# A change to a kernel

A Trainium2 kernel in Tile for eight cores. Each change is traced through the code before it is run; then its result is given, and at the end why.

## The reference

~~~python
import jax, jax.numpy as jnp
from jax import lax
import numpy as np
D_MODEL = 1024
BATCH = 1
SEQ = 1024
DEPTH = 1
CHUNK = 64
Q_BLOCK = 128
SB_HEADS = 8
SB_HEAD_DIM = 64
SB_WIDTH = SB_HEADS * SB_HEAD_DIM
HG_HEADS = 4
HG_HEAD_DIM = 128
HG_WIDTH = HG_HEADS * HG_HEAD_DIM
N_BRANCH = 2
D_FF = 4 * D_MODEL
IN_COLS = 3 * SB_WIDTH + 4 * HG_WIDTH + N_BRANCH * D_MODEL
EPS = 1e-6
kernel_name = "hybrid_stickbreak_hgrn2_gated_merge"
def rmsnorm(x, g):
    xf = x.astype(jnp.float32)
    y = xf * lax.rsqrt(jnp.mean(xf * xf, axis=-1, keepdims=True) + EPS)
    return y * g.astype(jnp.float32)
def split_heads(t, n_heads):
    b, s, w = t.shape
    return t.reshape(b, s, n_heads, w // n_heads).transpose(0, 2, 1, 3)
def merge_heads(t):
    b, h, s, d = t.shape
    return t.transpose(0, 2, 1, 3).reshape(b, s, h * d)
def stick_breaking_attention(q, k, v):
    b, h, s, dh = q.shape
    nb = s // Q_BLOCK
    scale = dh ** -0.5
    qb = q.reshape(b, h, nb, Q_BLOCK, dh).transpose(2, 0, 1, 3, 4)
    kpos = jnp.arange(s)
    def block(args):
        qi, i = args
        qpos = i * Q_BLOCK + jnp.arange(Q_BLOCK)
        z = jnp.einsum('bhqd,bhkd->bhqk', qi, k) * scale
        mask = kpos[None, :] < qpos[:, None]
        log_beta = jax.nn.log_sigmoid(z)
        log_rem = jnp.where(mask, log_beta - z, 0.0)
        between = lax.cumsum(log_rem, axis=3, reverse=True) - log_rem
        w = jnp.where(mask, jnp.exp(log_beta + between), 0.0)
        return jnp.einsum('bhqk,bhkd->bhqd', w, v)
    out = lax.map(block, (qb, jnp.arange(nb)))
    return out.transpose(1, 2, 0, 3, 4).reshape(b, h, s, dh)
def hgrn2_chunkwise(q, k, v, log_f):
    b, h, s, dk = q.shape
    dv = v.shape[-1]
    nc = s // CHUNK
    def to_chunks(t):
        return t.reshape(b, h, nc, CHUNK, t.shape[-1]).transpose(2, 0, 1, 3, 4)
    qc, kc, vc, gc = to_chunks(q), to_chunks(k), to_chunks(v), to_chunks(log_f)
    causal = jnp.arange(CHUNK)[:, None] >= jnp.arange(CHUNK)[None, :]
    def step(state, inp):
        qi, ki, vi, gi = inp
        bcum = jnp.cumsum(gi, axis=2)
        diff = bcum[:, :, :, None, :] - bcum[:, :, None, :, :]
        decay = jnp.exp(jnp.where(causal[:, :, None], diff, -jnp.inf))
        scores = jnp.einsum('bhtd,bhsd,bhtsd->bhts', qi, ki, decay)
        o = jnp.einsum('bhts,bhse->bhte', scores, vi) \
            + jnp.einsum('bhtd,bhde->bhte', qi * jnp.exp(bcum), state)
        b_last = bcum[:, :, -1:, :]
        k_dec = ki * jnp.exp(b_last - bcum)
        state = jnp.exp(b_last[:, :, 0, :])[..., None] * state \
            + jnp.einsum('bhsd,bhse->bhde', k_dec, vi)
        return state, o
    s0 = jnp.zeros((b, h, dk, dv), jnp.float32)
    _, o = lax.scan(step, s0, (qc, kc, vc, gc))
    return o.transpose(1, 2, 0, 3, 4).reshape(b, h, s, dv)
def hybrid_layer(x, layer, norm1_g, w_in, b_gate, lb_logits, hg_norm_g, w_o_sb, w_o_hg, w_out,
                 norm2_g, w_ff1, w_ff2):
    f32 = jnp.float32
    xn = rmsnorm(x, norm1_g[layer])
    u = xn @ w_in[layer].astype(f32)
    c = np.cumsum([SB_WIDTH, SB_WIDTH, SB_WIDTH, HG_WIDTH, HG_WIDTH, HG_WIDTH, HG_WIDTH, D_MODEL])
    q_sb, k_sb, v_sb, f_raw, i_hg, q_hg, g_hg, gate_sb, gate_hg = jnp.split(u, list(c), axis=-1)
    o_sb = stick_breaking_attention(split_heads(q_sb, SB_HEADS), split_heads(k_sb, SB_HEADS),
                                    split_heads(v_sb, SB_HEADS))
    o_sb = merge_heads(o_sb)
    lb_all = jnp.cumsum(jax.nn.softmax(lb_logits.astype(f32), axis=0), axis=0)
    lb = lb_all[layer]
    sig = jax.nn.sigmoid(f_raw)
    f = lb + (1.0 - lb) * sig
    log_f = jnp.log(f)
    k_hg = (1.0 - lb) * jax.nn.sigmoid(-f_raw)
    o_hg = hgrn2_chunkwise(split_heads(jax.nn.silu(q_hg), HG_HEADS), split_heads(k_hg, HG_HEADS),
                           split_heads(i_hg, HG_HEADS), split_heads(log_f, HG_HEADS))
    o_hg = rmsnorm(o_hg, hg_norm_g[layer].reshape(HG_HEADS, 1, HG_HEAD_DIM))
    o_hg = merge_heads(o_hg) * jax.nn.silu(g_hg)
    bg = b_gate[layer].astype(f32)
    g_a = jax.nn.sigmoid(gate_sb + bg[:D_MODEL])
    g_b = jax.nn.sigmoid(gate_hg + bg[D_MODEL:])
    merged = g_a * (o_sb @ w_o_sb[layer].astype(f32)) + g_b * (o_hg @ w_o_hg[layer].astype(f32))
    h = x.astype(f32) + merged @ w_out[layer].astype(f32)
    hn = rmsnorm(h, norm2_g[layer])
    a = jnp.square(jax.nn.relu(hn @ w_ff1[layer].astype(f32)))
    h = h + a @ w_ff2[layer].astype(f32)
    return h
def setup_float32(seed: int = 0) -> dict:
    key = jax.random.key(0)
    ks = jax.random.split(key, 14)
    f32 = jnp.float32
    def nrm(k, shape, fan_in):
        return jax.random.normal(k, shape, f32) * (fan_in ** -0.5)
    return {
        "x": jax.random.normal(ks[0], (BATCH, SEQ, D_MODEL), f32),
        "norm1_g": 1.0 + 0.05 * jax.random.normal(ks[1], (DEPTH, D_MODEL), f32),
        "w_in": nrm(ks[2], (DEPTH, D_MODEL, IN_COLS), D_MODEL),
        "b_gate": 0.05 * jax.random.normal(ks[3], (DEPTH, N_BRANCH * D_MODEL), f32),
        "lb_logits": 0.5 * jax.random.normal(ks[4], (DEPTH + 1, HG_WIDTH), f32),
        "hg_norm_g": 1.0 + 0.05 * jax.random.normal(ks[5], (DEPTH, HG_WIDTH), f32),
        "w_o_sb": nrm(ks[6], (DEPTH, SB_WIDTH, D_MODEL), SB_WIDTH),
        "w_o_hg": nrm(ks[7], (DEPTH, HG_WIDTH, D_MODEL), HG_WIDTH),
        "w_out": nrm(ks[8], (DEPTH, D_MODEL, D_MODEL), D_MODEL),
        "norm2_g": 1.0 + 0.05 * jax.random.normal(ks[9], (DEPTH, D_MODEL), f32),
        "w_ff1": nrm(ks[10], (DEPTH, D_MODEL, D_FF), D_MODEL),
        "w_ff2": nrm(ks[11], (DEPTH, D_FF, D_MODEL), D_FF),
        "final_g": 1.0 + 0.05 * jax.random.normal(ks[12], (D_MODEL,), f32),
    }
def reference_float32(x, norm1_g, w_in, b_gate, lb_logits, hg_norm_g, w_o_sb, w_o_hg, w_out,
              norm2_g, w_ff1, w_ff2, final_g):
    h = x.astype(jnp.float32)
    for layer in range(DEPTH):
        h = hybrid_layer(h, layer, norm1_g, w_in, b_gate, lb_logits, hg_norm_g, w_o_sb, w_o_hg,
                         w_out, norm2_g, w_ff1, w_ff2)
    return rmsnorm(h, final_g).astype(x.dtype)
_drawn_inputs = setup_float32
def setup_float32(seed=0):
    import zlib
    import numpy as np
    out = dict(_drawn_inputs(seed))
    spreads = {}
    factors = {'b_gate': 6.422, 'lb_logits': 2.921, 'hg_norm_g': 3.533}
    for name, (base, spread) in spreads.items():
        noise = np.random.default_rng([zlib.crc32(name.encode()), seed]).standard_normal(out[name].shape)
        drawn = base * np.exp(spread * noise) if base else spread * noise
        out[name] = __import__('jax').numpy.asarray(drawn.astype(out[name].dtype))
    for name, factor in factors.items():
        out[name] = (out[name] * factor).astype(out[name].dtype)
    return out
def setup_inputs():
    return {k: jnp.asarray(v).astype(jnp.bfloat16) for k, v in setup_float32(0).items()}
def reference(**inputs):
    out = reference_float32(**{k: v.astype(jnp.float32) for k, v in inputs.items()})
    return jax.tree.map(lambda v: v.astype(jnp.bfloat16), out)
~~~

## The kernel

This version passes the check below. Parts that the changes do not touch are left out, as marked.

~~~python
from concourse import mybir
import concourse.bass as bass
from concourse.libnrt import get_dma_mask_from_physical, logical_to_physical_core_id
from concourse.replica_groups import CoreAddress
from concourse.masks import make_identity, make_upper_triangular, make_lower_triangular
BF = mybir.dt.bfloat16
F = mybir.dt.float32
AF = mybir.ActivationFunctionType
ALU = mybir.AluOpType
EPS = 1e-6
GROUPS = [list(range(8))]
NEG = -30000.0
CLAMP = 80.0
NW1 = 17
NW2 = 18
PRE = 6
FA = 8
FB = 7
MID = 14
XA = 640
BIG = 1.0e30
def input_shard_spec():
    return {"x": (None, ("core_a", "core_b", "hbm"), None)}
class Buf:
    def __init__(self, cls, make):
        self.cls, self.make, self.tile, self.users = cls, make, None, 0
    def get(self):
        if self.tile is None:
            self.tile = self.make()
        return self.tile
class Plan:
    ENGS = ("PE", "ACT", "DVE", "POOL", "NET")
    LAT = {"PE": 0.2, "ACT": 0.14, "DVE": 0.12, "POOL": 0.15, "NET": 0.0}
    def __init__(self, caps):
        self.ops, self.writer, self.caps = [], {}, dict(caps)
    def op(self, eng, dur, fn, reads=(), writes=(), bufs=(), hold=()):
        deps = {self.writer[n] for n in list(reads) + list(writes) if n in self.writer}
        i = len(self.ops)
        engs = (eng,) if isinstance(eng, str) else eng
        durs = dur if isinstance(dur, tuple) else (dur,) * len(engs)
        self.ops.append(dict(engs=engs, durs=durs, fn=fn, deps=deps, bufs=list(bufs)))
        for b in list(bufs) + list(hold):
            b.users += 1
        for n in writes:
            self.writer[n] = i
        return i
    def emit(self, order):
        assert sorted(i for i, _ in order) == list(range(len(self.ops)))
        done = set()
        for i, e in order:
            o = self.ops[i]
            assert o["deps"] <= done and self.ENGS[e] in o["engs"]
            done.add(i)
            if o["fn"] is not None:
                o["fn"](self.ENGS[e])
def kernel(tc, ins, outs):
    nc = tc.nc
    out = outs[0]
    x = ins["x"]
    w_in = ins["w_in"][0]
    pid = nc.partition_id()
    half = pid % 2
    hp = (pid // 2) * 2
    hd = pid // 2
    def sync_dep(later, earlier):
        tc.add_manual_dep(later.ins, earlier.ins.name, mybir.DependencyInfo(mybir.DependencyClass.Sync, mybir.DependencyReason.DATA), reason="pace")
    def order_dep(later, earlier):
        tc.add_manual_dep(later.ins, earlier.ins.name, mybir.DependencyInfo(mybir.DependencyClass.NoSync, mybir.DependencyReason.DATA), reason="order")
    import contextlib
    es = contextlib.ExitStack()
    per = es.enter_context(tc.sbuf_pool(name="per", bufs=1))
    psum = es.enter_context(tc.psum_pool(name="psum", bufs=1))
    def mm_bank(dt=F, n=512):
        return psum.tile([128, n], dt, tag="mm", bufs=2, name="mmb")
    def z_bank():
        return psum.tile([128, 512], F, tag="z", bufs=4, name="zb")
    W1 = per.tile([128, 8, 4096], BF, tag="W1", name="W1")
    WOS = per.tile([128, 4, 1024], BF, tag="WOS", name="WOS")
    WOH = per.tile([128, 4, 1024], BF, tag="WOH", name="WOH")
    WOUT = per.tile([128, 8, 1024], BF, name="WOUT")
    ident = per.tile([128, 128], BF, name="ident")
    ones = per.tile([128, 128], BF, name="ones")
    prmT = per.tile([128, 40], F, name="prmT")
    xT = per.tile([128, 8, 128], BF, name="xT")
    gT_all = per.tile([128, 8, 2, 128], BF, name="gT_all")
    oR = per.tile([128, 2, 4, 128], BF, name="oR")
    epst = per.tile([128, 1], F, name="epst")
    ph1 = tc.sbuf_pool(name="ph1", bufs=1)
    p1 = ph1.__enter__()
    apool = tc.sbuf_pool(name="att", bufs=1)
    ap = apool.__enter__()
    earlyA = tc.sbuf_pool(name="earlyA", bufs=1, side="right")
    pa = earlyA.__enter__()
    xnT = pa.tile([128, 8, 8, 128], BF, name="xnT")
    orecv = per.tile([128, 2, 8, 128], BF, name="orecv")
    st_all = per.tile([128, 8, 128], BF, name="st_all")
    ccm = tc.collective(replica_groups=GROUPS, shared_outs=[xnT[:], gT_all[:], orecv[:], st_all[:]], sems=8)
    cc = ccm.__enter__()
    nc.scalar.preload_act_table_set("natural_log_exp_and_others")
    whi = pa.tile([128, 8, 128], BF, name="whi")
    wsb = pa.tile([128, 8, 192], BF, name="wsb")
    wg = pa.tile([128, 8, 256], BF, name="wg")
    prm = pa.tile([24, 128], BF, name="prm")
    prm2 = pa.tile([16, 128], BF, name="prm2")
    wh = [pa.tile([128, 8, 128], BF, name="wh%d" % n) for n in range(3)] + [whi]
    earlyX = tc.sbuf_pool(name="earlyX", bufs=1, side="right")
    px = earlyX.__enter__()
    xo = px.tile([128, 1024], BF, name="xo")
    nc.sync.dma_start(out=xo[:, 0:XA], in_=x[0][:, 0:XA])
    nc.scalar.dma_start(out=xo[:, XA:1024], in_=x[0][:, XA:1024])
    nc.scalar.dma_start(out=WOS[:, 0, 0:512], in_=ins["w_o_sb"][0][0:128, 0:512])
    nc.scalar.dma_start(out=prm[0:8, :], in_=ins["norm1_g"][0].rearrange("(a b) -> a b", b=128))
    nc.scalar.dma_start(out=prm[8:16, :], in_=ins["norm2_g"][0].rearrange("(a b) -> a b", b=128))
    wv3 = w_in.rearrange("(c p) f -> p c f", p=128)
    def load_wh(n):
        off = (1536, 2560, 3072, 2048)[n]
        return nc.sync.dma_start(out=wh[n][:], in_=wv3[:, :, bass.ds(hd * 128 + off, 128)])
    def load_sb(n):
        return nc.sync.dma_start(out=wsb[:, :, n * 64:(n + 1) * 64], in_=wv3[:, :, bass.ds(pid * 64 + n * 512, 64)])
    for n in range(3):
        load_sb(n)
    load_wh(0)
    nc.vector.memset(prm2[:], 0.0)
    nc.sync.dma_start(out=prm2[0:2, :], in_=ins["lb_logits"][:, bass.ds(hd * 128, 128)])
    nc.sync.dma_start(out=prm2[2:4, :], in_=ins["b_gate"][0, bass.ds(pid * 256, 256)].rearrange("(a b) -> a b", b=128))
    nc.sync.dma_start(out=prm2[4:5, :], in_=ins["hg_norm_g"][0:1, bass.ds(hd * 128, 128)])
    nc.vector.memset(ones[:], 1.0)
    make_identity(nc, ident[:])
    nc.gpsimd.dma_start(out=prm[16:24, :], in_=ins["final_g"].rearrange("(a b) -> a b", b=128))
    nc.vector.memset(epst[:], EPS)
    wb = z_bank()
    def warm(n, after=None):
        for _ in range(n):
            m_ = nc.tensor.matmul(wb[:, 0:128], lhsT=ones[:], rhs=ones[:], start=True, stop=True, skip_group_check=True)
            if after is not None:
                order_dep(m_, after)
        return m_
    w_ = warm(26)
    pp = mm_bank(BF, 1024)
    order_dep(nc.tensor.transpose(pp[:, 0:24], prm[:], ident[0:24, 0:24]), w_)
    nc.scalar.copy(prmT[:, 0:24], pp[:, 0:24])
    g1T = prmT[:, 0:8]
    g2T = prmT[:, 8:16]
    xnm = px.tile([128, 8, 128], BF, name="xnm")
    ss = p1.tile([128, 2], F, name="ss")
    xnv = xnm[:].rearrange("p c f -> p (c f)")
    nc.scalar.activation(xnv[:, 0:XA], xo[:, 0:XA], AF.Square, accum_out=ss[:, 0:1])
    nc.vector.tensor_tensor_reduce(xnv[:, XA:1024], xo[:, XA:1024], xo[:, XA:1024], 1.0 / 1024, EPS, ALU.mult, ALU.add, ss[:, 1:2])
    rs = p1.tile([128, 1], F, name="rs")
    nc.scalar.activation(rs[:], ss[:, 0:1], AF.Ln, scale=1.0 / 1024, bias=ss[:, 1:2])
    nc.scalar.activation(rs[:], rs[:], AF.Exp, scale=-0.5)
    xn = px.tile([128, 1024], BF, name="xn")
    pts = [psum.tile([128, 1024], BF, tag="z", bufs=4, name="pt") for _ in range(2)]
    for n, (a, b) in enumerate(((0, 2), (2, 8))):
        nc.vector.tensor_scalar(xn[:, a * 128:b * 128], xo[:, a * 128:b * 128], rs[:], None, op0=ALU.mult)
        for c in range(a, b):
            t_ = nc.tensor.transpose(pts[n][:, c * 128:(c + 1) * 128], xn[:, c * 128:(c + 1) * 128], ident[:])
    for q in range(4):
        cs = slice(q * 2, q * 2 + 2)
        ev = nc.vector.tensor_tensor(xnm[:, cs, :], pts[min(q, 1)][:].rearrange("p (c f) -> p c f", f=128)[:, cs, :],
                                g1T[:, cs].unsqueeze(2).to_broadcast([128, 2, 128]), op=ALU.mult)
        inc = cc.remote_dma_broadcast_einops(xnT[:, cs, :, :], xnm[:, cs, :], remote_sem=cc.sems[q], repeat="R p c f -> S p c R f")
    pt2 = mm_bank(BF, 1024)
    for c in range(8):
        m_ = nc.tensor.transpose(pt2[:, c * 128:(c + 1) * 128], xo[:, c * 128:(c + 1) * 128], ident[:])
        order_dep(m_, t_)
    nc.scalar.copy(xT[:].rearrange("p c f -> p (c f)"), pt2[:])
    w_ = warm(24, m_)
    loads = [load_wh(1), load_wh(3), load_wh(2)]
    sync_dep(loads[0], ev)
    loads.append(nc.sync.dma_start(out=wg[:], in_=wv3[:, :, bass.ds(pid * 256 + 3584, 256)]))
    lbd = p1.tile([128, 1], F, name="lbd")
    for q in range(4):
        cc.wait_inc(cc.sems[q], inc, acquire=[xnT[:, q * 2:q * 2 + 2, :, :]])
    earlyX.__exit__(None, None, None)
    earlyB = tc.sbuf_pool(name="earlyB", bufs=1, side="right", reuse_waits="tile")
    wp = earlyB.__enter__()
    ut = p1.tile([128, 128], BF, name="ut")
    make_upper_triangular(nc, ut[:], val=1.0, diag=False)
    negtri = p1.tile([128, 128], BF, name="negtri")
    make_lower_triangular(nc, negtri[:], val=-1.0, diag=True)
    negm = p1.tile([128, 128], BF, name="negm")
    make_lower_triangular(nc, negm[:], val=NEG, diag=True)
    negones = p1.tile([128, 128], BF, name="negones")
    nc.vector.memset(negones[:], -1.0)
    mb = p1.tile([128, 128], BF, name="mb")
    nc.gpsimd.memset(mb[:], 1.0)
    mb3 = mb[:].rearrange("p (n w) -> p n w", w=8)
    nc.gpsimd.affine_select(out=mb3, in_=mb3, pattern=[[-8, 16], [0, 8]], compare_op=ALU.is_ge, fill=0.0, base=0, channel_multiplier=1)
    nc.gpsimd.affine_select(out=mb3, in_=mb3, pattern=[[8, 16], [1, 8]], compare_op=ALU.is_ge, fill=0.0, base=0, channel_multiplier=-1)
    m8 = p1.tile([128, 128], BF, name="m8")
    nc.gpsimd.memset(m8[:], 0.0)
    m83 = m8[:].rearrange("p (n w) -> p n w", w=16)
    nc.gpsimd.memset(m83[:, :, 8:16], 1.0)
    nc.gpsimd.affine_select(out=m83, in_=m83, pattern=[[-16, 8], [0, 16]], compare_op=ALU.is_ge, fill=0.0, base=0, channel_multiplier=1)
    nc.gpsimd.affine_select(out=m83, in_=m83, pattern=[[16, 8], [0, 16]], compare_op=ALU.is_ge, fill=0.0, base=7, channel_multiplier=-1)
    par = p1.tile([128, 8], F, name="par")
    nc.gpsimd.memset(par[:], 0.0)
    nc.gpsimd.memset(par[:].rearrange("p (a b) -> p a b", b=2)[:, :, 1:2], 1.0)
    flO = p1.tile([128, 1], F, name="flO")
    nc.vector.tensor_copy(flO[:], par[:, bass.ds(pid, 1)])
    flE = p1.tile([128, 1], F, name="flE")
    nc.vector.tensor_scalar(flE[:], flO[:], -1.0, 1.0, op0=ALU.mult, op1=ALU.add)
    def load(dst, src, depth=4):
        d = nc.sync.dma_start(out=dst, in_=src)
        sync_dep(d, loads[-depth])
        loads.append(d)
    def stream(dst, src, piece):
        n = dst.shape[1]
        for a in range(0, n, piece):
            load(dst[:, a:a + piece, :], src[a * 128:(a + piece) * 128, :].rearrange("(a p) f -> p a f", p=128))
    load(WOS[:, 0, 512:1024], ins["w_o_sb"][0][0:128, 512:1024])
    stream(WOS[:, 1:4], ins["w_o_sb"][0][128:512], 1)
    stream(WOH, ins["w_o_hg"][0], 1)
    stream(WOUT, ins["w_out"][0], 1)
    def load_w1(i):
        a, hh = divmod(i, 4)
        load(W1[:, a, hh * 1024:(hh + 1) * 1024], ins["w_ff1"][0, a * 128:(a + 1) * 128, hh * 1024:(hh + 1) * 1024])
    for i in range(NW1):
        load_w1(i)
    xnf = xnT[:].rearrange("p c a f -> p c (a f)")
    QT = p1.tile([128, 1024], BF, name="QT")
    KT = p1.tile([128, 1024], BF, name="KT")
    order_dep(nc.vector.memset(KT[64:128, :], 0.0), ev)
    xo_off = bass.ds(half * 4, 4)
    osend = p1.tile([128, 2, 8, 128], BF, name="osend")
    order_dep(nc.vector.memset(osend[:, 0], 0.0), ev)
    incs, exps, last_pv = {}, [None], [None]
    Sz = [[p1.tile([128, 512], BF, name="Sx%d%d" % (g, j)) for j in range(2)] for g in range(2)]
# ... lines 230 to 232 left out
    gsend = p1.tile([128, 2, 8, 128], BF, name="gsend")
    vp = p1.tile([128, 8, 128], BF, name="vp")
    kT = p1.tile([128, 512], BF, name="kT")
    qT = p1.tile([128, 512], BF, name="qT")
    ggT = p1.tile([128, 512], BF, name="ggT")
    iv = p1.tile([128, 4, 128], BF, name="iv")
    Bx = p1.tile([128, 513], F, name="Bx")
    nc.gpsimd.memset(Bx[:, 0:1], 0.0)
    B = Bx[:, 1:513]
    sT = p1.tile([128, 4, 128], BF, name="sT")
    dec = p1.tile([128, 4], F, name="dec")
    S = p1.tile([128, 4, 128], F, name="S")
    Sb = p1.tile([128, 4, 128], BF, name="Sb")
    Sin = p1.tile([128, 128], BF, name="Sin")
    lb = p1.tile([128, 1], F, name="lb")
    omlb = p1.tile([128, 1], F, name="omlb")
    P = Plan({"mm": 2, "z": 4, "oT0": 1, "oT1": 1, "ze": 2, "sp": 4, "wt": 2, "D": 3, "E": 3, "xc": 2, "sg": 2,
              "ki": 1, "qi": 1, "qG": 1, "qb": 1, "S0": 2, "S1": 2, "X64": 1, "X32": 1, "X16": 1, "X8": 1})
    def new(cls):
# ... lines 252 to 257 left out
        if cls in ("oT0", "oT1"):
            return Buf(cls, lambda: psum.tile([128, 512], F, tag=cls, name=cls))
        if cls == "ze":
            return Buf(cls, lambda: ap.tile([128, 512], F, tag="ze", bufs=2, name="e"))
        if cls == "sp":
            return Buf(cls, lambda: ap.tile([128, 512], BF, tag="sp", bufs=4, name="sp"))
        if cls == "wt":
            return Buf(cls, lambda: ap.tile([128, 512], BF, tag="wt", bufs=2, name="wt"))
        if cls == "D":
            return Buf(cls, lambda: p1.tile([128, 512], F, tag="D", bufs=3, name="D"))
        if cls in ("xc", "sg"):
            return Buf(cls, lambda: wp.tile([128, 512], F, tag=cls, bufs=2, name=cls))
        if cls == "E":
            return Buf(cls, lambda: wp.tile([128, 512], BF, tag="E", bufs=3, name="E"))
        if cls in ("ki", "qi", "qG", "qb", "X64", "X32", "X16", "X8"):
            return Buf(cls, lambda: wp.tile([128, 512], BF, tag=cls, name=cls))
        return Buf(cls, lambda: None)
    MM = 0.263
# ... lines 276 to 279 left out
    DP = ("DVE", "POOL")
    def vg(e):
        return nc.gpsimd if e == "POOL" else nc.vector
    for nm, t_ in (("prm2", 8.8), ("xn0", 8.0), ("xn1", 9.45), ("xn2", 10.9), ("xn3", 12.35), ("whq", 14.4), ("whi", 15.9), ("whg", 17.4), ("wg", 18.9)):
        P.op("NET", t_, None, writes=[nm])
    def copy(e, out_, in_):
        return nc.scalar.copy(out_, in_) if e == "ACT" else nc.vector.tensor_copy(out_, in_)
    def v3(ap_):
        return ap_.rearrange("p (c f) -> p c f", f=128)
    bp = new("mmb")
    def par_tr(e):
        nc.tensor.transpose(bp.get()[:, 0:16], prm2[:], ident[0:16, 0:16])
    def par_copy(e):
        nc.vector.tensor_copy(prmT[:, 24:40], bp.get()[:, 0:16])
        nc.vector.tensor_tensor(lbd[:], prmT[:, 24:25], prmT[:, 25:26], op=ALU.subtract)
    def par_exp(e):
        for t_, sc_ in ((lb, -1.0), (omlb, 1.0)):
            nc.scalar.activation(t_[:], lbd[:], AF.Exp, scale=sc_)
    def par_rec(e):
        for t_ in (lb, omlb):
            nc.vector.tensor_scalar(t_[:], t_[:], 1.0, None, op0=ALU.add)
        for t_ in (lb, omlb):
            nc.vector.reciprocal(t_[:], t_[:])
# ... lines 303 to 306 left out
    def qk_mm(b, hh, cs):
        def fn(e):
            for c in cs:
                nc.tensor.matmul(b.get()[:], lhsT=wsb[:, c, 0:128], rhs=xnf[:, c, hh * 512:(hh + 1) * 512], start=(c == 0), stop=(c == 7))
        return fn
    def h_mm(b, n, cs):
        def fn(e):
            for c in cs:
                nc.tensor.matmul(b.get()[:], lhsT=wh[n][:, c, :], rhs=xnT[:, c, xo_off, :].rearrange("p a f -> p (a f)"), start=(c == 0), stop=(c == 7))
        return fn
    def chunks(mk, b, name, reads, extra):
        for q in range(4):
            P.op("PE", 2 * MM, mk(range(q * 2, q * 2 + 2)), reads=["xn%d" % q] + extra, writes=[name], bufs=[b])
# ... lines 320 to 327 left out
    def v_mm(cs):
        def fn(e):
            for c in cs:
                for tb in (7, 6, 5, 4, 3, 2, 1, 0):
                    nc.tensor.matmul(bv.get()[:, tb * 64:(tb + 1) * 64], lhsT=xnT[:, c, tb, :], rhs=wsb[:, c, 128:192], start=(tb == 7 and c == 0), stop=(c == 7), skip_group_check=True)
        return fn
# ... lines 334 to 340 left out
    def clamp(b, xc):
        return lambda e: nc.vector.tensor_scalar(xc.get()[:], b.get()[:], -CLAMP, None, op0=ALU.max)
    def actf(dst, src, f, **kw):
        def fn(e):
            return nc.scalar.activation(dst.get()[:], src.get()[:], f, **kw)
        return fn
# ... lines 347 to 358 left out
    def silu(n, bank, wname, outw, mul):
        b, x_, s_ = new(bank), new("xc"), new("sg")
        chunks(lambda cs: h_mm(b, n, cs), b, "p%d" % n, [], [wname])
        P.op("DVE", dvf(512), clamp(b, x_), reads=["p%d" % n], writes=["x%d" % n], bufs=[b, x_])
        P.op("ACT", act(512, 1), actf(s_, x_, AF.Exp, scale=-1.0), reads=["x%d" % n], writes=["e%d" % n], bufs=[x_, s_])
        P.op("ACT", act(512, 1), actf(s_, s_, AF.Ln, bias=1.0), reads=["e%d" % n], writes=["l%d" % n], bufs=[s_])
        P.op("ACT", act(512, 1), actf(s_, s_, AF.Exp, scale=-1.0), reads=["l%d" % n], writes=["s%d" % n], bufs=[s_])
        P.op("DVE", 0.66, lambda e: mul(x_.get(), s_.get()), reads=["s%d" % n, "prm"], writes=[outw], bufs=[x_, s_])
    silu(1, "oT1", "whq", "qT", lambda x_, s_: nc.vector.tensor_tensor(qT[:], x_[:], s_[:], op=ALU.mult))
    bi = new("mm")
    def i_mm(tb):
        def fn(e):
            for c in range(8):
                nc.tensor.matmul(bi.get()[:, tb * 128:(tb + 1) * 128], lhsT=xnT[:, c, bass.ds(half * 4 + tb, 1), :].rearrange("p a f -> p (a f)"), rhs=whi[:, c, :], start=(tb == 0 and c == 0), stop=(c == 7), skip_group_check=True)
        return fn
# ... lines 374 to 377 left out
    def dsub(eng, D, w, ref, name):
        def fn(e):
            Bv = B.rearrange("p (n w) -> p n w", w=w)
            r_ = (Bx[:, 0:512].rearrange("p (n w) -> p n w", w=w)[:, :, 0:1] if ref is None else Bv[:, :, ref:ref + 1]).to_broadcast([128, 512 // w, w])
            return (nc.gpsimd if e == "POOL" else nc.vector).tensor_tensor(D.get()[:].rearrange("p (n w) -> p n w", w=w), Bv, r_, op=ALU.subtract)
        P.op(eng, (1.0 if eng == "POOL" else 0.6) if isinstance(eng, str) else tuple(1.0 if x_ == "POOL" else 0.6 for x_ in eng), fn, reads=["B"], writes=[name], bufs=[D])
    def expmul(src, sname, val, vname, dst, name, scale=1.0):
        E = new("E")
        bufs = [src] if src is not None else []
        P.op("ACT", act(512, 1), lambda e: nc.scalar.activation(E.get()[:], src.get()[:] if src is not None else B, AF.Exp, scale=scale), reads=[sname], writes=[name + "E"], bufs=bufs + [E])
        P.op(DP, (dvb(512), pol(512)), lambda e: vg(e).tensor_tensor(dst.get()[:], E.get()[:], val[:], op=ALU.mult), reads=[name + "E", vname], writes=[name], bufs=[E, dst])
# ... lines 389 to 395 left out
    def tr(e):
        for c in range(4):
            nc.tensor.transpose(bk.get()[:, c * 128:(c + 1) * 128], ki.get()[:, c * 128:(c + 1) * 128], ident[:])
    P.op("PE", 0.27, tr, reads=["ki"], writes=["kdp"], bufs=[bk, ki])
    P.op(("ACT", "DVE"), (0.48, 0.6), lambda e: copy(e, E_kd.get()[:], bk.get()[:, 0:512]), reads=["kdp"], writes=["kd"], bufs=[bk, E_kd])
    def kv(e):
        for c in range(4):
            nc.tensor.matmul(bkv.get()[:, c * 128:(c + 1) * 128], lhsT=E_kd.get()[:, c * 128:(c + 1) * 128], rhs=iv[:, c, :], start=(c == 0), stop=True, skip_group_check=True)
    P.op("PE", 0.27, kv, reads=["kd", "iv"], writes=["kv"], bufs=[E_kd, bkv])
    def states(e):
        nc.vector.tensor_copy(S[:, 0, :], bkv.get()[:, 0:128])
        for c in range(1, 4):
            nc.vector.scalar_tensor_tensor(S[:, c, :], S[:, c - 1, :], dec[:, c:c + 1], bkv.get()[:, c * 128:(c + 1) * 128], op0=ALU.mult, op1=ALU.add)
    P.op("DVE", 1.37, states, reads=["kv", "dec"], writes=["S"], bufs=[bkv])
    P.op(DP, (0.34, 1.0), lambda e: vg(e).tensor_copy(Sb[:], S[:]), reads=["S"], writes=["Sb"])
    def st_send(e):
        inc = cc.remote_dma_broadcast_einops(st_all[:], Sb[:, 3, :], remote_sem=cc.sems[4], repeat="R p f -> S p R f")
        cc.wait_inc(cc.sems[4], inc, acquire=[st_all[:]])
# ... lines 414 to 417 left out
    for h in (64, 32, 16, 8):
        w = 2 * h
        D, E, X = new("D"), new("E"), new("X%d" % h)
        Xs[h] = X
        dsub(("DVE", "POOL"), D, w, h - 1, "D%d" % h)
        def lexp(e, D=D, E=E, h=h, w=w):
            Dv = D.get()[:].rearrange("p (n w) -> p n w", w=w)
            Ew = E.get()[:].rearrange("p (n w) -> p n w", w=w)
            nc.scalar.activation(Ew[:, :, 0:h], Dv[:, :, 0:h], AF.Exp, scale=-1.0)
            nc.scalar.activation(Ew[:, :, h:w], Dv[:, :, h:w], AF.Exp)
        def lmul(e, E=E, X=X, h=h, w=w, k=0):
            Xv = X.get()[:].rearrange("p (n w) -> p n w", w=w)
            Ev = E.get()[:].rearrange("p (n w) -> p n w", w=w)
            sl, src = ((slice(0, h), kT), (slice(h, w), qT))[k]
            vg(e).tensor_tensor(Xv[:, :, sl], Ev[:, :, sl], src[:].rearrange("p (n w) -> p n w", w=w)[:, :, sl], op=ALU.mult)
# ... lines 433 to 440 left out
    def score(b, l, r):
        def fn(e):
            for c in range(4):
                cs = slice(c * 128, (c + 1) * 128)
                nc.tensor.matmul(b.get()[:, cs], lhsT=l.get()[:, cs], rhs=r.get()[:, cs], start=(c == 0), stop=True, skip_group_check=True)
        return fn
# ... lines 447 to 457 left out
        def lcopy(e, pl=pl, h=h):
            plv = v3(pl.get()[:])
            for j in range(64 // h):
                s0 = j * 2 * h
                nc.vector.tensor_copy(sT[s0:s0 + h, :, s0 + h:s0 + 2 * h], plv[s0:s0 + h, :, s0 + h:s0 + 2 * h])
# ... lines 463 to 467 left out
    def hout(e):
        for c in range(4):
            cs = slice(c * 128, (c + 1) * 128)
            nc.tensor.matmul(po.get()[:, cs], lhsT=iv[:, c, :], rhs=sT[:, c, :], start=(c == 0), stop=False, skip_group_check=True)
            if c > 0:
                nc.tensor.matmul(po.get()[:, cs], lhsT=Sb[:, c - 1, :], rhs=qi.get()[:, cs], start=False, stop=False, skip_group_check=True)
        nc.tensor.matmul(po.get()[:], lhsT=Sin[:], rhs=qG.get()[:], start=False, stop=True, skip_group_check=True)
# ... lines 475 to 480 left out
    def oh_mul(e):
        incs["oh"] = nc.vector.tensor_tensor(osend[:, 0, bass.ds(half * 4, 4), :], v3(po.get()[:]), v3(og.get()[:]), op=ALU.mult)
    P.op("DVE", 0.65, oh_mul, reads=["og"], writes=["oh"], bufs=[og, po])
    def o_send(n):
        def fn(e):
            incs["o"] = cc.remote_dma_broadcast_einops(orecv[:, n], osend[:, n], remote_sem=cc.sems[6 + n], rearrange="R p S f -> S p R f")
        return fn
# ... lines 488 to 504 left out
        def softplus(e, z=z, e_=e_, sp=sp, r=r, lo=lo, diag=diag):
            nc.vector.scalar_tensor_tensor(sp.get()[:, r], e_.get()[:, r], 80.0, z.get()[:, r], op0=ALU.min, op1=ALU.max)
            if diag:
                nc.vector.tensor_tensor(sp.get()[:, lo:lo + 128], sp.get()[:, lo:lo + 128], ut[:], op=ALU.mult)
        P.op("DVE", dvf(n) + (0.26 if diag else 0), softplus, reads=[u_ + "l"], writes=[u_ + "sp"], bufs=[z, e_, sp])
        def tri(e, z=z, sp=sp, r=r, lo=lo, diag=diag, first=first):
            nc.tensor.matmul(z.get()[:, r], lhsT=negtri[:], rhs=sp.get()[:, r], start=False, stop=False, skip_group_check=True)
            if diag:
                nc.tensor.matmul(z.get()[:, lo:lo + 128], lhsT=ident[:], rhs=negm[:], start=False, stop=first, skip_group_check=True)
# ... lines 514 to 521 left out
        def wexp(e, z=z, wt=wt, r=r):
            exps[0] = nc.scalar.activation(wt.get()[:, r], z.get()[:, r], AF.Exp)
# ... lines 524 to 529 left out
        def pv(e, i=i, g=g, wt=wt, r=r, first=first):
            last_pv[0] = nc.tensor.matmul(oT[g].get()[:, r], lhsT=vp[:, i, :], rhs=wt.get()[:, r], start=first, stop=(i == 0), skip_group_check=True)
# ... lines 532 to 537 left out
                def g_mm(e, b=b, n=n, hh=hh, q=q):
                    for c in range(q * 2, q * 2 + 2):
                        nc.tensor.matmul(b.get()[:], lhsT=wg[:, c, n * 128:(n + 1) * 128], rhs=xnf[:, c, hh * 512:(hh + 1) * 512], start=(c == 0), stop=(c == 7))
                P.op("PE", 2 * MM, g_mm, reads=["wg", "xn3"], writes=["gt%d%d" % (n, hh)], bufs=[b])
            def g_ev(e, b=b, n=n, hh=hh):
                if e == "ACT":
                    nc.scalar.activation(gsend[:, n, hh * 4:hh * 4 + 4, :], v3(b.get()[:]), AF.Identity, bias=prmT[:, 26 + n:27 + n])
                else:
                    nc.vector.tensor_scalar(gsend[:, n, hh * 4:hh * 4 + 4, :], v3(b.get()[:]), prmT[:, 26 + n:27 + n], None, op0=ALU.add)
            P.op(("ACT", "DVE"), (0.57, 0.66), g_ev, reads=["gt%d%d" % (n, hh), "prm"], writes=["gs%d%d" % (n, hh)], bufs=[b])
    def g_send(e):
        incs["g"] = cc.remote_dma_broadcast_einops(gT_all[:], gsend[:], remote_sem=cc.sems[5], rearrange="R p n S f -> S p R n f")
# ... lines 550 to 587 left out
    W2a = pw.tile([128, 16, 1024], BF, name="W2a")
# ... lines 589 to 601 left out
    W2b = p2.tile([128, 16, 1024], BF, name="W2b")
# ... lines 603 to 613 left out
    mT = p2.tile([128, 8, 128], BF, name="mT")
    last_wo = [None]
    def wo(W, n, jj, b, other=None):
# ... lines 617 to 620 left out
        t = p2.tile([128, 4, 128], BF, tag="mt%d" % n, bufs=2, name="t")
# ... lines 622 to 640 left out
    hT = p2.tile([128, 8, 128], F, name="hT")
    hg = p2.tile([128, 8, 128], BF, name="hg")
# ... lines 643 to 656 left out
    aT = p2.tile([128, 32, 128], BF, name="aT")
    def ff1(m4, b, ks):
        for j in range(4):
            for k in ks:
                col = (m4 * 4 + j) * 128
                nc.tensor.matmul(b[:, j * 128:(j + 1) * 128], lhsT=W1[:, k, col:col + 128], rhs=hg[:, k, :], start=(j == 0 and k == 0), stop=(k == 7), skip_group_check=True)
# ... lines 663 to 667 left out
    s4 = p2.tile([128, 4, 128], F, tag="rl", bufs=2, name="s4")
# ... lines 669 to 673 left out
    rb = p2.tile([128, 1, 128], F, name="rb")
    nc.scalar.activation(rb[:, 0, :], bst[:, 0:128], AF.Ln, scale=1.0 / 1024, bias=epst[:])
    nc.scalar.activation(rb[:], rb[:], AF.Exp, scale=-0.5)
    for m4 in range(8):
# ... lines 678 to 680 left out
        r = p2.tile([128, 4, 128], F, tag="rl", bufs=2, name="r")
        nc.vector.scalar_tensor_tensor(r[:], fb[m4][:].rearrange("p (c f) -> p c f", f=128), 0.0, rb[:].to_broadcast([128, 4, 128]), op0=ALU.max, op1=ALU.mult)
        nc.scalar.activation(aT[:, m4 * 4:m4 * 4 + 4, :], r[:], AF.Square)
    NT = (80, 48)
    fin = per.tile([80, 2, 8, 1024], BF, tag="W1", name="fin")
# ... lines 686 to 688 left out
    RNG = ((1, 5, 8), (1, 4, 6, 8))
# ... lines 690 to 706 left out
    BLK = (range(0, 6), range(6, 8))
# ... lines 708 to 710 left out
    def ff2(hf, jj, ks):
        nt = NT[hf]
        for k in ks:
            for j, m in enumerate(BLK[jj]):
                nc.tensor.matmul(bbs[hf][jj][:, j * nt:(j + 1) * nt], lhsT=(W2a if k < 16 else W2b)[:, k % 16, m * 128:(m + 1) * 128], rhs=aT[:, k, hf * 80:hf * 80 + nt],
                                 start=(j == 0 and k == 0 and jj == 0), stop=(k == 31), skip_group_check=True)
    for hf, ks in ((0, range(16)), (1, range(PRE))):
        nc.tensor.matmul(bbs[hf][1][:, 0:2 * NT[hf]].rearrange("p (c f) -> p c f", f=NT[hf]), lhsT=ident[:], rhs=h67[:, :, hf * 80:hf * 80 + NT[hf]], start=True, stop=False, skip_group_check=True)
        for jj in range(2):
            ff2(hf, jj, ks)
    ff2(0, 0, range(16, 32))
    ybs = [p2.tile([128, 8, 80], BF, tag="yb", bufs=2, name="yb") for _ in range(2)]
    t0s = [p2.tile([80, 1024], BF, tag="t0", bufs=2, name="t0") for _ in range(2)]
    sqd = orecv[:, 1].rearrange("p a f -> p (a f)")
    dg = p2.tile([128, 8, 128], BF, name="dg")
    for m in range(8):
        nc.gpsimd.tensor_scalar(dg[:, m], ident[:], prmT[:, 16 + m:17 + m], None, op0=ALU.mult)
    def add_h(hf, jj):
        nt, blk = NT[hf], BLK[jj]
        js = slice(blk[0], blk[-1] + 1)
        return nc.vector.tensor_tensor(ybs[hf][:, js, 0:nt], bbs[hf][jj][:, 0:len(blk) * nt].rearrange("p (c f) -> p c f", f=nt), hT[:, js, hf * 80:hf * 80 + nt], op=ALU.add)
    def squares(hf, jj, sq):
        nt, blk = NT[hf], BLK[jj]
        js = slice(blk[0], blk[-1] + 1)
        if jj:
            zv = bbs[hf][1][:, 0:2 * nt].rearrange("p (c f) -> p c f", f=nt)
            nc.scalar.activation(sq[:, js, 0:nt], zv, AF.Square)
            return nc.vector.tensor_copy(ybs[hf][:, js, 0:nt], zv)
        nc.scalar.activation(sq[:, js, 0:nt], ybs[hf][:, js, 0:nt], AF.Square)
    def turn(hf, jj):
        nt, pts = NT[hf], {}
        for m in BLK[jj]:
            if m in (0, 4):
                pts[m] = psum.tile([128, 512], F, tag="oT%d" % (m // 4), name="pt")
            elif m == 6:
                pts[m] = mm_bank()
            o = 0 if m < 4 else 4 if m < 6 else 6
            nc.tensor.matmul(pts[o][0:nt, (m - o) * 128:(m - o + 1) * 128], lhsT=ybs[hf][:, m, 0:nt], rhs=dg[:, m], start=(m == o), stop=True, skip_group_check=True)
        return pts
    def rows(hf, pts):
        for m, pt in pts.items():
            n = 512 if m == 0 else 256
            copy("DVE" if m else "ACT", t0s[hf][0:NT[hf], m * 128:m * 128 + n], pt[0:NT[hf], 0:n])
    sq = orecv[:, 0]
    for hf in range(2):
        nt, t0 = NT[hf], t0s[hf]
        if hf:
            ff2(1, 0, range(MID + FB, 32))
        add_h(hf, 0)
        squares(hf, 0, sq)
        s3 = sqd[:, 0:3 * nt].rearrange("p (a f) -> p a f", f=nt)
        nc.gpsimd.tensor_tensor(s3, sq[:, 0:3, 0:nt], sq[:, 3:6, 0:nt], op=ALU.add)
        if hf:
            ff2(1, 1, range(PRE, 26))
        else:
            ff2(1, 0, range(PRE, PRE + FA))
        pts = turn(hf, 0)
        if hf:
            ff2(1, 1, range(26, 32))
        else:
            ff2(1, 0, range(PRE + FA, MID))
            ff2(0, 1, range(16, 32))
        rows(hf, pts)
        squares(hf, 1, sq)
        if not hf:
            ff2(1, 0, range(MID, MID + FB))
        bss = mm_bank()[0:nt, 0:1]
        for i, l_ in enumerate((s3[:, 0], s3[:, 1], s3[:, 2], sq[:, 6, 0:nt], sq[:, 7, 0:nt])):
            nc.tensor.matmul(bss, lhsT=l_, rhs=ones[:, 0:1], start=(i == 0), stop=(i == 4))
        pts = turn(hf, 1)
        ry = p2.tile([80, 1], F, tag="ry", bufs=2, name="ry")
# ... lines 782 to 789 left out
~~~

## The check

Each version is built for the chip and then run in the instruction-level simulator with its race detector on. The run must end, and the outputs must be finite and agree with the reference within bounds. A version can fail by a data race, a semaphore race, a deadlock, NaN or inf, wrong values, a read of memory that it has not written, or a refusal by the build. The simulator fills memory that was never written with NaN and refuses most reads of bytes that still belong to an earlier tile. Tile gives a tile its slot at its first write; tiles of one tag take their slots in the order in which the code first writes them, while other ready work may be reordered; a deadlock over slots is found when the kernel is built.

## Change 1, to the kernel above

~~~diff
--- before.py
+++ after.py
@@ -16,7 +16,7 @@
 PRE = 6
 FA = 8
 FB = 7
-MID = 14
+MID = 13
 XA = 640
 BIG = 1.0e30
 def input_shard_spec():
~~~

### Trace

1. The diff has one hunk. It sets `MID = 13` in place of 14. `MID` is a Python constant that appears in three printed places: `ff2(1, 0, range(PRE + FA, MID))`, `ff2(1, 0, range(MID, MID + FB))` and `ff2(1, 0, range(MID + FB, 32))`. All three work on `bbs[1][0]`, the PSUM accumulator of the second token part (`hf` = 1, `NT[1]` = 48 tokens) and of output blocks `BLK[0]` = 0..5. No shape, pool tag or semaphore is named with it.

2. The k ranges given to `ff2(1, 0, ...)` are listed in issue order, with `PRE = 6`, `FA = 8`, `FB = 7`.
 - The opening loop has `(1, range(PRE))`, which gives k = 0..5.
 - In trip `hf` = 0, `ff2(1, 0, range(PRE, PRE + FA))` gives k = 6..13.
 - In the same trip, `range(PRE + FA, MID)` is range(14, 13), which is empty. Before the change it was range(14, 14), also empty.
 - Then `range(MID, MID + FB)` is range(13, 20), which gives k = 13..19. Before the change it was 14..20.
 - In trip `hf` = 1, `range(MID + FB, 32)` is range(20, 32), which gives k = 20..31. Before the change it was 21..31.

 The total is 6 + 8 + 0 + 7 + 12 = 33 block steps, where the contraction has 32. Before the change it was 6 + 8 + 0 + 7 + 11 = 32. Block k = 13 is visited twice and no block is missed.

3. Does the second visit of k = 13 add, or does it only overwrite with the same value? The matmul has `start=(j == 0 and k == 0 and jj == 0)`. For k = 13 that is False on both visits. By the Trainium skill's PSUM page, a matmul without the first flag accumulates wherever the written bit is set, and the earlier k = 0..12 matmuls have set it for these columns. So the product of `W2a[:, 13, m*128:(m+1)*128]` with `aT[:, 13, 80:128]` is added twice for m = 0..5. Nothing subtracts it in the printed lines.

4. Could the group be closed wrongly or the flags disturb another group? `stop=(k == 31)` is still reached only in the last call, range(20, 32), and k = 0 is still issued once. The opening of the accumulator is unchanged, so only the sum differs.

5. Are the operands of the moved steps available? k = 13 uses `W2a` (k < 16) and `aT[:, 13, ...]`, both already read by the first visit. k = 20 moves from trip 0 to trip 1, so its read of `W2b` comes later, never earlier. The added matmuls stay on TensorE ahead of `add_h(1, 0)`, which is issued after `ff2(1, 0, range(MID + FB, 32))` and reads the same bank. Tile tracks that dependency from the tile accesses, so no new unordered access arises. The same reads with 6 extra matmuls cannot form a slot cycle here, as no tile is allocated by them and every tile they access is accessed again later anyway.

6. How large is the error? `add_h(1, 0)` puts `bbs[1][0]` plus `hT` into `ybs[1][:, 0:6, 0:48]`, which goes through `turn` and `rows` to the output, and through `squares` into the norm. The activations are squared relu of values near unit normal, so their mean square is about 1.5. `w_ff2` is drawn with variance 1/4096. One block of 128 rows therefore contributes a variance of 1.5 · 128 / 4096 ≈ 0.047, a deviation of about 0.22. The row h has a deviation of roughly 1.6 to 1.7 (x near 1, plus the merged branch, plus ff2 near 1.2). The final output of unit scale is thus off by about 0.13 typically, in 768 of 1024 columns for 48 of each 128 tokens. bf16 rounding is below 0.01 at that scale, so the excess lies far outside rounding.

7. Could an unseen line compensate? Lines 690 to 706, 708 to 710 and 782 to 789 are not printed; the printed calls already cover 0..31 for this accumulator, with 13 twice. The printed lines decide the sum.

8. Weighing: the only fault found is the doubled k = 13 term in `bbs[1][0]`. It is met on every schedule, since it is fixed when the loops are unrolled. All values stay finite, reads stay within written tiles, and the ordering is unchanged. The forecast is a run that ends, with finite outputs that disagree with the reference for tokens 80..127 of each core.

Verdict before the run: it gives wrong values (chance of passing: 3 in 100).

### Result

The version gave wrong values.

~~~text
AssertionError: relative error 5.669869e-02 > 2e-2
assert 0.056698685744692855 < 0.02
~~~

## Trying a fix

Step 2 found this fault: k = 13 enters `bbs[1][0]` twice, which the reported relative error 5.669869e-02 against the bound 2e-2 bears out. A repair must end the first range at `MID`. `FA = 7` makes `PRE + FA` equal 13 and keeps the new `MID`.

~~~diff
--- before.py
+++ after.py
@@ -15,5 +15,5 @@
 NW2 = 18
 PRE = 6
-FA = 8
+FA = 7
 FB = 7
 MID = 13
~~~

The calls on `bbs[1][0]` now take k = 0..5, 6..12, none, 13..19 and 20..31, which is 32 steps with each block once. The start and stop matmuls are unchanged, and no tile or semaphore is added. Block 13 is merely issued later, before `add_h(1, 0)`. The remaining risk is an unprinted use of `FA` or `MID`, or a second fault hidden by the wrong sum; both look small. Chance of passing: 96 in 100.

The patched version passed the check.

The run confirms that with `FA = 7` the sum agrees within the bound, though the patched version was not run on a chip. It cures the fault: each block is added once, `MID = 13` stays whole, and no ordering is added. The try was too strict in saying that a repair must end the first range at `MID`: the range that overlapped is `range(PRE, PRE + FA)`, and it may also end below `MID`, since `range(PRE + FA, MID)` fills the rest. It gives up one block of matmuls between `add_h(0, 0)` and `turn(0, 0)`, since k = 13 now comes after that turn. No other printed range of `ff2` overlaps or leaves a gap.

## Why change 1 failed

The rule is that the ranges of one accumulator must cover each k once. By the Trainium skill's PSUM page, a matmul without the first flag adds where the written bit is set, so a repeated step counts twice. The kernel before the change was protected because `PRE + FA` = 14 does not exceed `MID` = 14; no printed line asserts that `PRE + FA` is at most `MID`. A chip would add the term twice as well (not run).

The trace in hindsight. Steps 2 and 3 decided it, and their counts hold on a recount: 6 + 8 + 0 + 7 + 12 = 33, as does 1.5 · 128 / 4096 ≈ 0.047 in step 6.

Step 6 is low at "roughly 1.6 to 1.7": it leaves out the 3.533 on `hg_norm_g`, which by a rough estimate lifts h to about 2.0. The error in the affected entries is then nearer 0.11 than 0.13. Over 3/4 of the columns and 3/8 of the tokens, 0.11 averages to about 0.06 in root mean square, close to the reported error if the message uses such a norm.

The passing run of the patched version settles step 7's doubt: no left-out line compensates. Step 5 rests partly on left-out loading lines, and both runs reached the value comparison.

To carry over. When a constant that bounds one part of a split contraction changes, write out every range of that accumulator in issue order and check that each k occurs exactly once: an end below its start is silently empty in Python, and the next range then overlaps the last.
